# A change to a kernel

A Trainium2 kernel in raw Bass. Each change is traced through the code before it is run; then its result is given, and at the end why.

## The inputs

From the reference program:

~~~python
D_MODEL = 1024
BATCH = 1
SEQ = 256
DEPTH = 1
DEC_BATCH = 8
DEC_SEQ = 4
PAST_LEN = 2048
PAGE_SIZE = 128
D_PLE = 256
EPS = 1e-6
CONV_W = 4
W_LRU = D_MODEL
LRU_BLOCKS = 8
LRU_BW = W_LRU // LRU_BLOCKS
LRU_C = 8.0
D_INNER = 2 * D_MODEL
SSD_HEADDIM = 64
SSD_HEADS = D_INNER // SSD_HEADDIM
SSD_GROUPS = 8
SSD_HPG = SSD_HEADS // SSD_GROUPS
SSD_STATE = 128
SSD_GN = SSD_GROUPS * SSD_STATE
SSD_CONV_DIM = D_INNER + 2 * SSD_GN
SSD_CHUNK = 128
IN_COLS = 2 * W_LRU + D_INNER + SSD_CONV_DIM + SSD_HEADS + 2 * D_MODEL
N_EGROUPS = 4
EXP_PER_GROUP = 4
N_EXPERTS = N_EGROUPS * EXP_PER_GROUP
TOP_K = 2
D_FF_E = 512
kernel_name = 'hybrid_rglru_ssd_hmoe_step'
~~~

The reference program's inputs, by name, type and shape:

~~~text
x_prompt: float32 [1, 256, 1024]
x_sample: float32 [8, 4, 1024]
state_lru_h: float32 [1, 8, 1024]
state_lru_conv: float32 [1, 8, 3, 1024]
state_ssd: float32 [1, 8, 32, 64, 128]
state_ssd_conv: float32 [1, 8, 3, 4096]
p_prompt: float32 [1, 1, 256, 256]
p_sample: float32 [1, 8, 4, 256]
g_mix: float32 [1, 1024]
w_in: float32 [1, 1024, 10272]
lru_conv_w: float32 [1, 4, 1024]
lru_conv_b: float32 [1, 1024]
lru_wa: float32 [1, 8, 128, 128]
lru_ba: float32 [1, 1024]
lru_wx: float32 [1, 8, 128, 128]
lru_bx: float32 [1, 1024]
lru_lambda: float32 [1, 1024]
ssd_conv_w: float32 [1, 4, 4096]
ssd_conv_b: float32 [1, 4096]
ssd_dt_bias: float32 [1, 32]
ssd_A_log: float32 [1, 32]
ssd_D: float32 [1, 32]
ssd_norm_g: float32 [1, 2048]
w_br_lru: float32 [1, 1024, 1024]
w_br_ssd: float32 [1, 2048, 1024]
w_out: float32 [1, 1024, 1024]
g_ffn: float32 [1, 1024]
w_router_g: float32 [1, 1024, 4]
b_router_g: float32 [1, 4]
w_router_e: float32 [1, 1024, 16]
b_router_e: float32 [1, 16]
w1: float32 [1, 16, 1024, 512]
w3: float32 [1, 16, 1024, 512]
w2: float32 [1, 16, 512, 1024]
w_ple_proj: float32 [1, 256, 1024]
g_ple: float32 [1, 1024]
g_ple_gate: float32 [1, 1024]
w_ple_gate: float32 [1, 1024, 1024]
g_final: float32 [1024]
~~~

## The kernel

This version passes the check below. Parts that the changes do not touch are left out, as marked.

~~~python
from contextlib import ExitStack
import numpy as np
import concourse.bass as bass
from concourse import mybir
F32 = mybir.dt.float32
F32R = mybir.dt.float32r
I32 = mybir.dt.int32
ALU = mybir.AluOpType
ACT = mybir.ActivationFunctionType
AX = mybir.AxisListType
ds = bass.ds
P = 128
D = 1024
KC = D // P
NP = 256
NB, NT = 8, 4
NS = NB * NT
T = NP + NS
QC = 2
TOK = [(0, P), (P, P), (NP, NS)]
G = 8
H = 32
PAD = 3 + NP + NB * (3 + NT)
SMP = 3 + NP
CVW = PAD - 3
EPS = 1e-6
NE, NEG, EPG, FF = 16, 4, 4, 512
FC = FF // P
S = 64
XSTEPS = (2 * T - 1) // S
CPE = -(-T // S)
TB = 96
TK = [(0, TB), (TB, TB), (2 * TB, TB)]
BT = 4
SB = BT * S
LS = 2 * BT
NPR = 6
RING = 2 * NPR
WLOD = 256
LOD = 704
O_LRU, O_LGATE, O_Z, O_XS = 0, 1024, 2048, 4096
O_B, O_C, O_DT, O_GA, O_GB = 6144, 7168, 8192, 8224, 9248
IN_COLS = 10272
C_SW, C_SB, C_LW, C_NG, C_GMIX, C_GFFN, C_GPLE, C_GPG, C_GFIN, C_LB, C_BA, C_BX, C_LAM, C_END = (
    0, 128, 160, 192, 208, 216, 224, 232, 240, 248, 256, 264, 272, 280)
K_ID, K_TRI, K_NEG, K_TRIS, K_NEGS, K_BM, K_TIE, K_ONE = 0, 128, 256, 384, 416, 448, 456, 460
K_IOTA = 588
K_E64, K_D64, K_ROW, K_THR = K_IOTA + SB, K_IOTA + SB + 1, K_IOTA + SB + 2, K_IOTA + SB + 3
K_END = K_THR + CPE - 1
# ... lines 50 to 68 left out
    def __init__(self, sem, per=0, credit=0):
        self.sem, self.per, self.credit = sem, per, credit
    def at(self, g, k):
        return g * self.per + (k + self.credit)
class Chain:
    def __init__(self, eng, sem):
        self.eng, self.sem, self.base, self.k, self.g, self.per = eng, sem, 0, 0, 0, 0
    def enter(self, g, per):
        self.base += self.k
        self.g, self.per, self.k = g, per, 0
    def peel(self, g):
        self.g, self.k = g, 0
    def leave(self, steps):
        assert self.k == self.per, (self.k, self.per)
        self.base += steps * self.per
        self.g, self.per, self.k = 0, 0, 0
    def __call__(self, ins):
        self.k += 1
        ins.then_inc(self.sem, 1)
        self.eng.wait_ge(self.sem, self.g * self.per + (self.base + self.k))
    def tell(self, ins, sig, k):
        ins.then_inc(sig.sem, 1)
        self.eng.wait_ge(sig.sem, sig.at(self.g, k))
    def step(self, ins, steps, name):
        ins.then_inc(steps.sem, 1)
        self.eng.wait_ge(steps.sem, steps.at(name))
class Steps:
    def __init__(self, sem, names):
        self.sem, self.names = sem, list(names)
    def at(self, name):
        return self.names.index(name) + 1
def build(nc, a):
    with ExitStack() as ctx:
        def sb(name, shape):
            return ctx.enter_context(nc.sbuf_tensor(name, shape, F32))
        def sem(name):
            return ctx.enter_context(nc.semaphore(name))
        def sig(name, per=0, credit=0):
            return Signal(sem(name), per, credit)
        bank = [ctx.enter_context(nc.psum_tensor(f"bank{i}", [P, 512], F32)) for i in range(8)]
        bP, bT, bCB, bCU, bY, bYO = bank[0:2], bank[2], bank[3], bank[4], bank[5:7], bank[7]
        NSLOT = 12
        mixer, moe = ExitStack(), ExitStack()
        def sbm(name, shape):
            return mixer.enter_context(nc.sbuf_tensor(name, shape, F32))
        def sbe(name, shape, dt=F32):
            return moe.enter_context(nc.sbuf_tensor(name, shape, dt))
# ... lines 116 to 132 left out
        TT = sb("TT", [P, T])
# ... lines 134 to 136 left out
        steps = ctx.enter_context(nc.sbuf_tensor("steps", [1, NE + XSTEPS + 1], I32))
        whi = [mixer.enter_context(nc.sbuf_tensor(f"whi{i}", [P, D], F32R)) for i in range(2)]
        wlo = [mixer.enter_context(nc.sbuf_tensor(f"wlo{i}", [P, D], F32R)) for i in range(2)]
# ... lines 140 to 143 left out
        h_hi = mixer.enter_context(nc.sbuf_tensor("h_hi", [P, KC, T], F32R))
        h_lo = mixer.enter_context(nc.sbuf_tensor("h_lo", [P, KC, T], F32R))
# ... lines 146 to 149 left out
        TM = sbm("TM", [P, 3, 3, H])
# ... lines 151 to 165 left out
        br_lo = smalls.enter_context(nc.sbuf_tensor("br_lo", [P, 24, T], F32R))
# ... lines 167 to 175 left out
        AB = sbe("AB", [P, 2, 3])
# ... lines 177 to 183 left out
        br_hi = halves.enter_context(nc.sbuf_tensor("br_hi", [P, 24, T], F32R))
# ... lines 185 to 191 left out
        def wblk(s_):
            return wb[:, s_] if s_ < 6 else wb2[:, (s_ - 4) % 6]
        def wflat(s_):
            return wblk(s_).rearrange("p a b -> p (a b)")
        def wpair(m):
            if m < 3:
                return wb[:, 2 * m:2 * m + 2].rearrange("p u a b -> p (u a b)")
            if m < NPR:
                at = (2 * m - 4) % 6
                return wb2[:, at:at + 2].rearrange("p u a b -> p (u a b)")
            return (wb3a[:, m - NPR] if m < 8 else wb3[:, m - 8]).rearrange("p u a b -> p (u a b)")
# ... lines 203 to 237 left out
        XB = [0, 1, 2, 4, 5, 6, 7, 0]
        EB = [0, 1, 2, 4, 5, 6]
        R4 = [bT, bCB, bCU, bYO]
        bX, bG, bGT, bE = bank[0], bank[2], bank[3], bank[4]
        BACK = [bank[1], bank[5], bank[6], bank[7]]
        BR = UP = [(bP[0], bP[1]), (bY[0], bY[1])]
        BR_LO = [0, 4, 5, 1, 2, 3]
        def rv(o, n, pat=None, **kw):
            w = rt[:, o:o + n]
            return w.rearrange(pat, **kw) if pat else w
# ... lines 248 to 262 left out
        pe_pro = Steps(sem("pe_pro"), [f"x{k}" for k in range(KC)] + ["par", "hist", "rms", "dt", "atok", "cum", "tm"])
        act_pro = Steps(sem("act_pro"), [f"sq{k}" for k in range(KC)] + ["rs", "A"] + [f"hh{k}" for k in range(KC)] + ["z", "ln", "dte"])
        dve_pro = Steps(sem("dve_pro"), [f"x{k}" for k in range(KC)] + ["par", "hist"] + [f"hT{k}" for k in range(KC)]
                        + ["hl", "ax", "u", "soft", "aT", "atok", "cum", "dteT", "tm"])
        dve_ch, act_ch, pool_ch = sem("dve_ch"), sem("act_ch"), sem("pool_ch")
        w_large, w_small_dve, w_small_pool = sig("w_large", 10), sig("w_small_dve", 10), sig("w_small_pool", 10)
        projected = sig("projected", 10, 2)
        proj_free = sig("proj_free", 10, 2)
# ... lines 271 to 282 left out
        SN = [(bCU, CU_ready, CU_free, 5), (bT, T_ready, T_free, 9), (bCU, CU_ready, CU_free, 6), (bY[0], Y_ready, Y_free, 3)]
# ... lines 284 to 317 left out
        LAST = [bank[i] for i in (0, 5, 6, 7, 2, 3, 1, 4)]
# ... lines 319 to 338 left out
        BLOCKS = [(O_XS, 256), (O_XS + 128, 256), (O_B, 128), (O_C, 128), (O_LRU, 128),
                  (O_Z, 256), (O_Z + 128, 256), (O_LGATE, 128), (O_GA, 128), (O_GB, 128)]
        def branch_blocks(eng, split):
            with eng.Fori(0, 3) as i:
                for s in range(6):
                    split(i, s, (s + 2) % 6)
            for s in range(4):
                split(3, s, s + 2)
        block = ctx.enter_context(nc.Block())
        @block.sync
        def _(sp_):
# ... lines 350 to 370 left out
            def load(s, dst, src):
                if nload[s] > 0:
                    sp_.wait_ge(used[s], nload[s])
                eng.dma_start(dst, src).then_inc(landed[s], 16)
                nload[s] += 1
            for s in range(10):
                o, w = BLOCKS[s]
                if s >= 5:
                    sp_.wait_ge(w_small_dve.sem, w_small_dve.at(0, s - 4))
                    sp_.wait_ge(w_small_pool.sem, w_small_pool.at(0, s - 4))
                eng.dma_start(wblk(s % 5), w_in[:, :, o:o + P]).then_inc(landed[s % 5], 16)
            eng.dma_start(wg[:, 0, :], wa[:, 0, :]).then_inc(gate_landed, 16)
# ... lines 383 to 388 left out
            sp_.wait_ge(act_pro.sem, act_pro.at("dte"))
            sp_.wait_ge(dve_pro.sem, dve_pro.at("tm"))
            sp_.wait_ge(pe_pro.sem, pe_pro.at("tm"))
            for j in range(2):
                eng.dma_start(Sin[:, j], st_in[j * P:(j + 1) * P]).then_inc(sin_landed, 16)
            with sp_.Fori(1, G) as g:
                col1, col2, row2 = sp_.snap(g * 128), sp_.snap(g * 256), sp_.snap(g * 256 + P)
                for s in range(10):
                    o, w = BLOCKS[s]
                    col = {128: col1, 256: col2}[w]
                    sp_.wait_ge(w_small_dve.sem, w_small_dve.at(g, s - 4))
                    sp_.wait_ge(w_small_pool.sem, w_small_pool.at(g, s - 4))
                    if s == 4:
                        sp_.wait_ge(Y_ready.sem, Y_ready.at(g - 1, 1))
# ... lines 403 to 411 left out
            def branch(j, o, free):
                for s, src in ((o, w_lru[:, :, ds(j * P, P)]), (o + 1, w_ssd[:, 0:8, ds(j * P, P)]),
                               (o + 2, w_ssd[:, 8:16, ds(j * P, P)])):
                    free(s)
                    eng.dma_start(wblk(s), src).then_inc(landed[s], 16)
            def last_step(s):
                if s < 5:
                    sp_.wait_ge(w_small_dve.sem, w_small_dve.at(G, s - 4))
                    sp_.wait_ge(w_small_pool.sem, w_small_pool.at(G, s - 4))
            branch(0, 0, last_step)
            branch(1, 3, last_step)
# ... lines 423 to 428 left out
            for s in range(6, 10):
                eng.dma_start(wblk(s), w_out[:, :, (s - 6) * P:(s - 5) * P]).then_inc(landed[s], 16)
            sp_.wait_ge(w_small_dve.sem, w_small_dve.at(G, 2))
            sp_.wait_ge(w_small_pool.sem, w_small_pool.at(G, 2))
            with sp_.Fori(1, 4) as i:
                def split_before(s):
                    sp_.wait_ge(b_small_dve.sem, b_small_dve.at(i, s + 1 - 6))
                    sp_.wait_ge(b_small_pool.sem, b_small_pool.at(i, s + 1 - 6))
# ... lines 437 to 448 left out
            def expert_pair(i, e):
                if i < 4:
                    w, h = (w1, w3)[i % 2], i // 2
                    return w[e, :, 4 * h:4 * h + 4, :]
                return w2[e, :, 2 * (i - 4):2 * (i - 4) + 2, :]
            def pair_load(m, src):
                n = src.shape[1]
                eng.dma_start(wpair(m).rearrange("p (k f) -> p k f", k=n), src).then_inc(w_land[m], 16)
# ... lines 457 to 468 left out
            def pair_free(q, j, i):
                sp_.wait_ge(w_free.sem, w_free.at(q, 4 * j + (i // 2 + 1 if i < 4 else i - 1)))
# ... lines 471 to 492 left out
            eng.dma_start(a["new_lru_h_p"].rearrange("l b (c x) -> (l b c) x", x=P), lrowo[0:8, :]).then_inc(d_out, 16)
            eng.dma_start(a["new_lru_h_s"].rearrange("l b (c x) -> (l b c) x", x=P), lrowo[8:72, :]).then_inc(d_out, 16)
            sp_.wait_ge(dve_end.sem, dve_end.at("out5"))
            eng.dma_start(a["y_prompt"][0].rearrange("(c p) d -> p c d", p=P), yrow[:, 0:2, :]).then_inc(d_out, 16)
            eng.dma_start(a["y_sample"].rearrange("b t d -> (b t) d"), yrow[0:NS, 2, :]).then_inc(d_out, 16)
            sp_.wait_ge(d_out, 16 * 8)
            sp_.wait_ge(state_out, 16 * 3 * G + 1)
        @block.gpsimd
        def _(pool):
            eng = nc.gpsimd
            ch = Chain(pool, pool_ch)
            pool.sem_inc(stashed.sem, 5)
            pool.wait_ge(dve_pro.sem, dve_pro.at("tm"))
            pool.wait_ge(pe_pro.sem, pe_pro.at("tm"))
            def small(g, b):
                s = b % 10 % 5
                pool.wait_ge(w_large.sem, w_large.at(g, b + 1))
                eng.tensor_tensor(wlo[b % 2][:, WLOD:D], wflat(s)[:, WLOD:D], whi[b % 2][:, WLOD:D].bitcast(F32),
                                  ALU.subtract).then_inc(w_small_pool.sem, 1)
            small(0, 0)
            small(0, 1)
            with pool.Fori(0, G) as g:
                ch.enter(g, 5)
                for i, (src, at) in enumerate(((cstS, 2 * g), (cstS, 2 * g + 1), (cstS, g + 16), (cstS, g + 24), (cstL, g))):
                    pool.wait_ge(conv_done.sem, g * 5 + (i + 1))
                    pool.wait_ge(stashed.sem, g * 5 + (i + 1))
                    v = pads[i][:, SMP:PAD].rearrange("p (b r) -> p b r", r=7)[:, :, 0:3]
                    ch.tell(eng.tensor_copy(v, src[:, :, ds(at, 1)].rearrange("p (b r) o -> p b (r o)", r=3)), pad_hist, i + 1)
                pool.wait_ge(YO_ready.sem, YO_ready.at(g, 0))
                ch.tell(eng.tensor_tensor(Dg, cumT[:].unsqueeze(1).to_broadcast([H, 4, T]),
                                          cst[0:H, ds(g * 4, 4)].unsqueeze(2).to_broadcast([H, 4, T]), ALU.mult), dg_ready, 1)
                for i, (dst, at) in enumerate(((stS, 2 * g), (stS, 2 * g + 1), (stS, g + 16), (stS, g + 24), (stL, g))):
                    small(g, i + 2)
                    pool.wait_ge(proj_free.sem, proj_free.at(g, i + 1))
                    ch(eng.tensor_copy(dst[:, 0:3, ds(at, 1)].rearrange("p r o -> p (r o)"), pads[i][:, NP:NP + 3]))
                    v = pads[i][:, SMP:PAD].rearrange("p (b r) -> p b r", r=7)[:, :, 4:7]
                    ch.tell(eng.tensor_copy(dst[:, 3:27, ds(at, 1)].rearrange("p (b r) o -> p b (r o)", r=3), v), stashed, i + 1)
                small(g, 7)
                for c, (t0, n) in enumerate(TOK):
                    if c == 0:
                        pool.wait_ge(CU_free.sem, CU_free.at(g, 1))
                    else:
                        pool.wait_ge(diff_ready.sem, diff_ready.at(g, c))
                    t = tw[:, c, :] if c < 2 else tws[:]
                    m = cst[0:n, K_NEG:K_NEG + P] if c < 2 else cst[0:n, K_NEGS:K_NEGS + NS]
                    t4 = t.rearrange("p (h q) -> p h q", h=4)
                    ch.tell(eng.tensor_tensor(t4, t4, m.unsqueeze(1).to_broadcast([n, 4, n]), ALU.add), masked, c + 1)
                    pool.wait_ge(T_free.sem, T_free.at(g, c + 1))
                    ch.tell(eng.tensor_tensor(xdte[0:n, c, :].rearrange("p (h e) -> p h e", h=4),
                                              xdt[0:n, c, :].rearrange("p (h e) -> p h e", h=4),
# ... lines 543 to 548 left out
                small(g, 10)
                pool.wait_ge(CU_free.sem, CU_free.at(g, 3))
                for j in range(2):
                    pool.wait_ge(sin_landed, g * 32 + 32)
                    if j == 0:
                        pool.wait_ge(state_out, g * 48 + 1)
                    dec = ex[:, j, P + NT - 1:P + NS:NT]
                    ch.tell(eng.tensor_tensor(Snew[:, j], Sin[:, j], dec.unsqueeze(2).to_broadcast([P, NB, P]), ALU.mult), sdec_ready, j + 1)
                small(g, 11)
            ch.leave(G)
            def branch_small(i, s, slot):
                pool.wait_ge(b_large.sem, b_large.at(i, s + 3))
                eng.tensor_tensor(wlo[s % 2][:, LOD:D], wflat(slot)[:, LOD:D], whi[s % 2][:, LOD:D].bitcast(F32),
                                  ALU.subtract).then_inc(b_small_pool.sem, 1)
            pool.sem_inc(b_small_pool.sem, 6 + 2)
            branch_blocks(pool, branch_small)
            pool.wait_ge(br_small.sem, br_small.at(0, 6))
            pool.wait_ge(b_done.sem, b_done.at(3, 6))
            eng.memset(y_sb[:], 0.0).then_inc(y_ready.sem, 1)
            eng.memset(back[1][:], 0.0).then_inc(back_ready.sem, 1)
        @block.scalar
        def _(act):
# ... lines 571 to 578 left out
            for k in range(KC):
                act.wait_ge(dve_pro.sem, dve_pro.at(f"x{k}"))
                act_f(sq[:, k, :], xT[:, k, :], ACT.Square).then_inc(act_pro.sem, 1)
            act.wait_ge(pe_pro.sem, pe_pro.at("rms"))
            ch(act_f(rsP[:], bCB[:, 0:T], ACT.Ln, bias=EPS, scale=1.0 / D))
            ch.step(act_f(rsP[:], rsP[:], ACT.Exp, scale=-0.5), act_pro, "rs")
            act.wait_ge(d_small, 48)
            ch.step(act_f(Acol, hc[:, 1:2], ACT.Exp), act_pro, "A")
            for k in range(KC):
                act.wait_ge(dve_pro.sem, dve_pro.at(f"hT{k}"))
                act_f(h_hi[:, k, :], ya[:, k, :], ACT.Copy).then_inc(act_pro.sem, 1)
            def large(g, b):
                act.wait_ge(landed[b % 10 % 5], g * 32 + 16 * (1 + b // 5))
                act_f(whi[b % 2][:], wflat(b % 10 % 5), ACT.Copy).then_inc(w_large.sem, 1)
            large(0, 0)
            large(0, 1)
            act.wait_ge(dve_pro.sem, dve_pro.at("ax"))
            ch.step(act_f(sp[2], sp[1], ACT.Exp, scale=-1.0), act_pro, "z")
            act.wait_ge(dve_pro.sem, dve_pro.at("u"))
            ch.step(act_f(sp[4], sp[3], ACT.Ln), act_pro, "ln")
            act.wait_ge(dve_pro.sem, dve_pro.at("dteT"))
            ch.step(act_f(dteT, dteT, ACT.Exp), act_pro, "dte")
            act.sem_inc(proj_free.sem, 2)
            act.sem_inc(silu_done.sem, 4)
            act.sem_inc(T_free.sem, 1)
            act.sem_inc(CB_free.sem, 1)
            def samples(v):
                return v.rearrange("p (b t) -> p b t", t=NT)
            def new_tokens(v, r0):
                return v[:, SMP:PAD].rearrange("p (b r) -> p b r", r=7)[:, :, r0:r0 + NT]
            with act.Fori(0, G) as g:
                ch.enter(g, 11)
                def evac(i):
                    act.wait_ge(projected.sem, projected.at(g, i + 1))
                    large(g, i + 2)
                    act.wait_ge(conv_done.sem, conv_done.at(g, i + 1 - 5))
                    act.wait_ge(stashed.sem, stashed.at(g, i + 1 - 5))
                    ch(act_f(pads[i][:, 3:SMP], bP[i % 2][:, 0:NP], ACT.Copy))
                    ch.tell(act_f(new_tokens(pads[i], 3), samples(bP[i % 2][:, NP:T]), ACT.Copy), proj_free, i + 1)
                def silu(i):
                    act.wait_ge(conv_done.sem, conv_done.at(g, i + 1))
                    ch(act_f(xbc[i][:, 0:NP], cv[i % 2][:, 0:NP], ACT.Silu))
                    ch.tell(act_f(samples(xbc[i][:, NP:T]), new_tokens(cv[i % 2], 0), ACT.Silu), silu_done, i + 1)
                def decay(c):
                    act.wait_ge(masked.sem, masked.at(g, c + 1))
                    t = tw[:, c, :] if c < 2 else tws[:]
                    ch.tell(act_f(t, t, ACT.Exp), decay_ready, c + 1)
                def raw(i, dst):
                    act.wait_ge(projected.sem, projected.at(g, i + 1))
                    large(g, i + 2)
                    ch.tell(act_f(dst, bP[i % 2][:, 0:T], ACT.Copy), proj_free, i + 1)
                def from_T(k, dst, n):
                    act.wait_ge(T_ready.sem, T_ready.at(g, k))
                    ch.tell(act_f(dst, bT[:, 0:n], ACT.Copy), T_free, k)
# ... lines 633 to 643 left out
                for j in range(2):
                    act.wait_ge(projected.sem, projected.at(g, 6 + j))
                    large(g, 7 + j)
                    if j == 0:
# ... lines 648 to 654 left out
                def decay_rows(c):
                    n = TOK[c][1]
                    act.wait_ge(diff_ready.sem, diff_ready.at(g, c))
                    for h in range(2):
                        p = slice(64 * h, 64 * h + 64)
                        ins = act_f(ex[p, :, P * (c - 1):P * (c - 1) + n],
                                    bCU[p, 0:4 * n].rearrange("p (j h q) -> p j h q", j=2, h=2)[:, :, h, :], ACT.Exp)
                    ch.tell(ins, CU_free, c + 1)
# ... lines 663 to 690 left out
            def branch_large(i, s, slot):
                act.wait_ge(landed[slot], i * 16 + 16 * (2 * G * (slot < 5) + (s + 2) // 6 + 1))
                act.wait_ge(b_done.sem, b_done.at(i, s + 1))
                act_f(whi[s % 2][:], wflat(slot), ACT.Copy).then_inc(b_large.sem, 1)
            branch_blocks(act, branch_large)
            act.wait_ge(gates_ready, 2)
# ... lines 697 to 719 left out
            ch.step(act_f(rs2, rs2, ACT.Exp, scale=-0.5), act_mid, "ers")
            def hi(i):
                c, hf = i // 2, i % 2
                n = TB
                act.wait_ge(pe_mid.sem, pe_mid.at(f"ht{i}"))
                ch.step(act_f(htok[:, c, 512 * hf:512 * hf + 512], R4[i % 4][0:n, :], ACT.Copy), act_mid, f"hi{i}")
# ... lines 726 to 739 left out
            def x_out(u, n, b, dst):
                act.wait_ge(gathered.sem, n)
                act_f(dst[:, 2 * u:2 * u + 2, :].rearrange("p k s -> p (k s)"), b[:, :], ACT.Copy).then_inc(x_ready.sem, 1)
# ... lines 743 to 760 left out
            def square_x4(j):
                act.wait_ge(dve_end.sem, dve_end.at(f"x4_{j}"))
                ch.step(act_f(sq[:, j, :], xT[:, j, :], ACT.Square), act_end, f"sy{j}")
# ... lines 764 to 775 left out
        def _(dve):
            v = nc.vector
            ch = Chain(dve, dve_ch)
            for k in range(KC):
                dve.wait_ge(pe_pro.sem, pe_pro.at(f"x{k}"))
                v.tensor_copy(xT[:, k, :], bank[XB[k]][:, 0:T]).then_inc(dve_pro.sem, 1)
            dve.wait_ge(pe_pro.sem, pe_pro.at("par"))
            ch.step(v.tensor_copy(par[:], bank[4][:, 0:C_END]), dve_pro, "par")
            for i in range(5):
                ch(v.memset(pads[i][:, 0:3], 0.0))
            ch(v.memset(sp[0], 0.0))
            dve.wait_ge(pe_pro.sem, pe_pro.at("hist"))
            cs = cstS[:].rearrange("p a b -> p (a b)")
            ch(v.tensor_copy(cs[:, 0:512], bank[1][:, :]))
# ... lines 790 to 792 left out
            def norm(dst, src, col, r, steps, name):
                for k in range(KC):
                    v.scalar_tensor_tensor(out=dst[:, k, :], in0=src[:, k, :], scalar=par[:, col + k:col + k + 1],
                                           in1=r, op0=ALU.mult, op1=ALU.mult).then_inc(steps.sem, 1)
                assert steps.at(f"{name}{KC - 1}") == steps.at(f"{name}0") + KC - 1
# ... lines 798 to 803 left out
            def small(g, b):
                s = b % 10 % 5
                dve.wait_ge(w_large.sem, w_large.at(g, b + 1))
                v.tensor_tensor(wlo[b % 2][:, 0:WLOD], wflat(s)[:, 0:WLOD], whi[b % 2][:, 0:WLOD].bitcast(F32),
                                ALU.subtract).then_inc(w_small_dve.sem, 1)
            small(0, 0)
            small(0, 1)
            dve.wait_ge(pe_pro.sem, pe_pro.at("dt"))
            dve.wait_ge(d_small, 48)
            ch(v.tensor_scalar(sp[0][0:H, 0:T], bank[4][0:H, 0:T], hc[:, 0:1], None, ALU.add))
# ... lines 814 to 826 left out
            ch.step(v.tensor_scalar(aT, sp[0][0:H, 0:T], Acol, -1.0, ALU.mult, ALU.mult), dve_pro, "aT")
            dve.wait_ge(pe_pro.sem, pe_pro.at("atok"))
            ch(v.tensor_copy(Dt[:], bank[5][:, P:P + 16]))
            ch(v.tensor_copy(atok[:, 0:2, :].rearrange("p c h -> p (c h)"), bank[5][:, 0:2 * H]))
            ch.step(v.tensor_copy(atok[0:NS, 2, :], bank[5][0:NS, 2 * H:3 * H]), dve_pro, "atok")
            dve.wait_ge(pe_pro.sem, pe_pro.at("cum"))
            ch.step(v.tensor_copy(cumT[:], bank[6][0:H, 0:T]), dve_pro, "cum")
            for c in range(QC):
# ... lines 835 to 837 left out
            ch.step(v.tensor_tensor(dteT[:, NP:T].rearrange("p (b t) -> p b t", t=NT), ct[:, :, NT - 1:NT].to_broadcast([H, NB, NT]),
                                    ct, ALU.subtract), dve_pro, "dteT")
            dve.wait_ge(pe_pro.sem, pe_pro.at("tm"))
            tmb = bank[7][:, 0:9 * H].rearrange("p (k c h) -> p k c h", k=3, c=3)
            ch(v.tensor_copy(TM[:, :, 0:2, :].rearrange("p k c h -> p k (c h)"), tmb[:, :, 0:2, :].rearrange("p k c h -> p k (c h)")))
            ch.step(v.tensor_copy(TM[0:NS, :, 2, :], tmb[0:NS, :, 2, :]), dve_pro, "tm")
# ... lines 844 to 849 left out
            def new_tokens(w):
                return w[:, SMP:PAD].rearrange("p (b r) -> p b r", r=7)[:, :, 0:NT]
            def samples(w):
                return w.rearrange("p (b t) -> p b t", t=NT)
            with dve.Fori(0, G) as g:
# ... lines 855 to 874 left out
                def tokens(c):
                    n = TOK[c][1]
                    dve.wait_ge(T_ready.sem, T_ready.at(g, c + 1))
                    ch(v.tensor_tensor(xdt[0:n, c, :].rearrange("p (h e) -> p h e", h=4), bT[0:n, 0:256].rearrange("p (h e) -> p h e", h=4),
                                       TM[0:n, 0, c, ds(g * 4, 4)].unsqueeze(2).to_broadcast([n, 4, 64]), ALU.mult))
                    ch.tell(v.tensor_copy(btok[0:n, c, :], bT[0:n, 256:384]), T_free, c + 1)
                def diff(c):
                    n = TOK[c][1]
                    t = tw[:, c, :] if c < 2 else tws[:]
                    dve.wait_ge(CU_ready.sem, CU_ready.at(g, c + 1))
                    ins = v.tensor_tensor(t.rearrange("p (h q) -> p h q", h=4), bCU[0:n, 0:4 * n].rearrange("p (h q) -> p h q", h=4),
                                          TM[0:n, 1, c, ds(g * 4, 4)].unsqueeze(2).to_broadcast([n, 4, n]), ALU.subtract)
                    ch.tell(ins, CU_free, 1) if c == 0 else ch.tell(ins, diff_ready, c)
                def weights(c):
                    t0, n = TOK[c]
                    t = tw[:, c, :] if c < 2 else tws[:]
                    dve.wait_ge(decay_ready.sem, decay_ready.at(g, c + 1))
                    dve.wait_ge(CB_ready.sem, CB_ready.at(g, 1))
                    t4 = t.rearrange("p (h q) -> p h q", h=4)
                    ch.tell(v.tensor_tensor(t4, t4, bCB[0:n, t0:t0 + n].unsqueeze(1).to_broadcast([n, 4, n]), ALU.mult), W_ready, c + 1)
# ... lines 895 to 943 left out
                def new_states(k):
                    j, hf = k // 2, k % 2
                    b, ready, free, n = SN[k]
                    dve.wait_ge(ready.sem, ready.at(g, n))
                    dve.wait_ge(sdec_ready.sem, sdec_ready.at(g, j + 1))
                    t = Snew[:, j, 4 * hf:4 * hf + 4, :].rearrange("p b n -> p (b n)")
                    ch.tell(v.tensor_tensor(t, t, b[:, :], ALU.add), free, n)
# ... lines 951 to 953 left out
                ch(v.tensor_tensor(yb[:, ds(2 * g, 2), P:T], yb[:, ds(2 * g, 2), P:T], yot, ALU.add))
                dve.wait_ge(proj_free.sem, proj_free.at(g, 7))
                ch.tell(v.tensor_tensor(yb[:, ds(2 * g, 2), :], yb[:, ds(2 * g, 2), :], zs[:], ALU.mult), y_done, 1)
                small(g, 11)
# ... lines 958 to 980 left out
                def branch_small(s):
                    dve.wait_ge(b_large.sem, b_large.at(i, s + 3))
                    slot = (s + 2) % 6
                    v.tensor_tensor(wlo[s % 2][:, 0:LOD], wflat(slot)[:, 0:LOD], whi[s % 2][:, 0:LOD].bitcast(F32),
                                    ALU.subtract).then_inc(b_small_dve.sem, 1)
# ... lines 986 to 994 left out
            def merge(i, jj):
                dve.wait_ge(gates_ready, 2)
                dve.wait_ge(b_done.sem, b_done.at(i, 3 * jj + 3))
                ch(v.tensor_tensor(u[:], BR[jj][0][:, 0:T], ga[:, ds(2 * i + jj, 1), :].rearrange("p o t -> p (o t)"), ALU.mult))
                ch(v.tensor_tensor(ii[:], BR[jj][1][:, 0:T], gb[:, ds(2 * i + jj, 1), :].rearrange("p o t -> p (o t)"), ALU.mult))
                ch.tell(v.tensor_tensor(mg[:, ds(2 * i + jj, 1), :].rearrange("p o t -> p (o t)"), u[:], ii[:], ALU.add), br_done, jj + 1)
# ... lines 1001 to 1015 left out
            def first_max(oh, x, m):
                ch(v.tensor_reduce(m, x, AX.X, ALU.max))
                ch(v.tensor_tensor(oh, x, bc(m, 4), ALU.is_equal))
                ch(v.tensor_tensor(oh, oh, tie, ALU.mult))
                ch(v.tensor_reduce(r_m2, oh, AX.X, ALU.max))
                ch(v.tensor_tensor(oh, oh, bc(r_m2, 4), ALU.is_equal))
# ... lines 1022 to 1075 left out
            iota = cst[0:TB, K_IOTA:K_IOTA + SB]
            def match_slots(last):
                for c in range(3):
                    ch(v.tensor_scalar(eA[:, c, :], iota, AB[0:TB, 0, c:c + 1], None, ALU.is_equal))
                for c in range(3):
                    ch(v.scalar_tensor_tensor(out=pick[:, c, :], in0=iota, scalar=AB[0:TB, 1, c:c + 1], in1=eA[:, c, :],
                                              op0=ALU.is_equal, op1=ALU.add))
                last(v.tensor_scalar(AB[0:TB], AB[0:TB], -float(SB), None, ALU.add))
# ... lines 1084 to 1133 left out
        def _(pe):
# ... lines 1135 to 1137 left out
            for k in range(KC):
                if k == 7:
                    pe.wait_ge(dve_pro.sem, dve_pro.at("x0"))
                for c, (t0, n) in enumerate(TOK):
                    ins = tr(bank[XB[k]][:, t0:t0 + n], xrow[0:n, c, k * P:(k + 1) * P], ident[0:n, 0:n])
                ins.then_inc(pe_pro.sem, 1)
            pe.wait_ge(d_par, 16 * 13)
            pe.wait_ge(dve_pro.sem, dve_pro.at("x3"))
            for t, n in enumerate((P, P, 24)):
                ins = tr(bank[4][:, t * P:t * P + n], prow[0:n, t, :], ident[0:n, 0:n])
            ins.then_inc(pe_pro.sem, 1)
            pe.wait_ge(d_row, 48)
            for t in range(4):
# ... lines 1151 to 1153 left out
            for t in range(2):
                tr(bank[2][:, 256 + 96 * t:352 + 96 * t], lrow[0:96, t, :], ident[0:96, 0:96])
            tr(bank[2][:, 448:512], hrow[0:64], ident[0:64, 0:64]).then_inc(pe_pro.sem, 1)
            def rms(b, src, steps, names, order=range(KC)):
                for n, k in enumerate(order):
                    if names:
                        pe.wait_ge(names[0].sem, names[0].at(f"{names[1]}{k}"))
                    ins = mm(b[:, 0:T], ones, src[:, k, :], start=(n == 0), stop=(n == KC - 1))
                ins.then_inc(steps.sem, 1)
            rms(bCB, sq, pe_pro, (act_pro, "sq"))
            pe.wait_ge(d_wdt, 16)
            for k in range(KC):
                pe.wait_ge(dve_pro.sem, dve_pro.at(f"hT{k}"))
                ins = mm(bank[4][0:H, 0:T], wdt[:, k, :], ya[:, k, :], start=(k == 0), stop=(k == KC - 1))
            ins.then_inc(pe_pro.sem, 1)
            pe.wait_ge(dve_pro.sem, dve_pro.at("aT"))
            for c, (t0, n) in enumerate(TOK):
                tr(bank[5][0:n, c * H:(c + 1) * H], aT[:, t0:t0 + n], ident[0:H, 0:H])
            for h in range(2):
                ins = mm(bank[5][64 * h:64 * h + 64, P:P + 16], hc[:, 2:3].to_broadcast([H, 64]), ident[0:H, h:H:2], start=True, stop=True)
            ins.then_inc(pe_pro.sem, 1)
            pe.wait_ge(dve_pro.sem, dve_pro.at("atok"))
            for c, (t0, n) in enumerate(TOK):
                m = tri if c < 2 else cst[0:NS, K_TRIS:K_TRIS + NS]
                ins = mm(bank[6][0:H, t0:t0 + n], atok[0:n, c, :], m, start=True, stop=True)
            ins.then_inc(pe_pro.sem, 1)
            pe.wait_ge(act_pro.sem, act_pro.at("dte"))
            for i, src in enumerate((sp[0][0:H, 0:T], cumT[:], dteT)):
                for c, (t0, n) in enumerate(TOK):
                    ins = tr(bank[7][0:n, (3 * i + c) * H:(3 * i + c + 1) * H], src[:, t0:t0 + n], ident[0:H, 0:H])
            ins.then_inc(pe_pro.sem, 1)
            pe.wait_ge(dve_pro.sem, dve_pro.at("tm"))
            pe.sem_inc(YO_ready.sem, 1)
            pe.wait_ge(dve_pro.sem, dve_pro.at("hl"))
            pe.sem_inc(projected.sem, 2)
            with pe.Fori(0, G) as g:
                def proj(i):
                    pe.wait_ge(w_small_dve.sem, w_small_dve.at(g, i + 1))
                    pe.wait_ge(w_small_pool.sem, w_small_pool.at(g, i + 1))
                    pe.wait_ge(proj_free.sem, proj_free.at(g, i - 1))
                    for k in range(KC):
                        hi, lo = (t[i % 2][:, k * P:(k + 1) * P] for t in (whi, wlo))
                        mm(bP[i % 2][:, 0:T], hi, h_hi[:, k, :], start=(k == 0), stop=False)
                        mm(bP[i % 2][:, 0:T], hi, h_lo[:, k, :], start=False, stop=False)
                        ins = mm(bP[i % 2][:, 0:T], lo, h_hi[:, k, :], start=False, stop=(k == KC - 1))
                    ins.then_inc(projected.sem, 1)
                def token_major(c):
                    t0, n = TOK[c]
                    pe.wait_ge(T_free.sem, T_free.at(g, c))
                    for i in range(3):
                        ins = tr(bT[0:n, i * P:(i + 1) * P], xbc[i][:, t0:t0 + n], ident)
                    ins.then_inc(T_ready.sem, 1)
                def cum_rows(c):
                    t0, n = TOK[c]
                    pe.wait_ge(CU_free.sem, CU_free.at(g, c))
                    mm(bCU[:, 0:4 * n].rearrange("p (h q) -> p h q", h=4), cst[0:H, K_ONE:K_ONE + P], Dg[:, :, t0:t0 + n],
                       start=True, stop=True).then_inc(CU_ready.sem, 1)
                def y_diag(c):
                    t0, n = TOK[c]
                    pe.wait_ge(W_ready.sem, W_ready.at(g, c + 1))
                    w = (tw[:, c, :] if c < 2 else tws[:]).rearrange("p (h q) -> p h q", h=4)
                    for j in range(2):
                        for h in range(2):
                            ins = mm(bY[j][64 * h:64 * h + 64, t0:t0 + n], xdt[0:n, c, (2 * j + h) * 64:(2 * j + h + 1) * 64],
                                     w[:, 2 * j + h, :], start=True, stop=True)
                    return ins
                def state_T(j, hf):
                    k = 5 + 2 * j + hf
                    if j == 0 and hf == 0:
                        pe.wait_ge(sin_landed, g * 32 + 32)
                    pe.wait_ge(T_free.sem, T_free.at(g, k - 1))
                    for b in range(4):
                        ins = tr(bT[:, b * P:(b + 1) * P], Sin[:, j, 4 * hf + b, :], ident)
                    ins.then_inc(T_ready.sem, 1)
                def y_state(j):
                    pe.wait_ge(T_free.sem, T_free.at(g, 6 + 2 * j))
                    for b in range(NB):
                        ins = mm(bYO[:, j * 160 + P + NT * b:j * 160 + P + NT * b + NT], sT[:, b, :],
                                 xbc[3][:, NP + NT * b:NP + NT * b + NT], start=True, stop=True)
                    return ins
                def new_states(k):
                    j, hf = k // 2, k % 2
                    b, ready, free, n = SN[k]
                    pe.wait_ge(free.sem, free.at(g, n - 1))
                    mm(b[:, :], xdte[0:NS, 2, j * P:(j + 1) * P], Bm[:, 4 * hf:4 * hf + 4, :].rearrange("p b n -> p (b n)"),
                       start=True, stop=True).then_inc(ready.sem, 1)
                for i in range(6):
                    proj(i)
                pe.wait_ge(silu_done.sem, silu_done.at(g, 4))
                pe.wait_ge(CB_free.sem, CB_free.at(g, 0))
                for c, (t0, n) in enumerate(TOK):
                    ins = mm(bCB[0:n, t0:t0 + n], xbc[2][:, t0:t0 + n], xbc[3][:, t0:t0 + n], start=True, stop=True)
                ins.then_inc(CB_ready.sem, 1)
                token_major(0)
                pe.wait_ge(dg_ready.sem, dg_ready.at(g, 1))
                cum_rows(0)
                proj(6)
                pe.wait_ge(gate_landed, g * 32 + 32)
                pe.wait_ge(conv_done.sem, conv_done.at(g, 5))
                pe.wait_ge(Y_free.sem, Y_free.at(g, 0))
                mm(bY[0][:, 0:T], wg[:, 0, :], u[:], start=True, stop=True)
                mm(bY[1][:, 0:T], wg[:, 1, :], u[:], start=True, stop=True).then_inc(Y_ready.sem, 1)
                token_major(1)
                cum_rows(1)
                proj(7)
                token_major(2)
                cum_rows(2)
                proj(8)
                pe.wait_ge(xdte_ready.sem, xdte_ready.at(g, 1))
                pe.wait_ge(T_free.sem, T_free.at(g, 3))
                mm(bT[:, 0:256], btok[:, 0, :], xdte[:, 0, :], start=True, stop=True).then_inc(T_ready.sem, 1)
                pe.wait_ge(Y_free.sem, Y_free.at(g, 1))
                y_diag(0)
                state_T(0, 0)
                y_diag(1)
                pe.wait_ge(YO_free.sem, YO_free.at(g, 0))
                for j in range(2):
                    mm(bYO[:, 160 * j:160 * j + P], sprev[:, j * P:(j + 1) * P], xbc[3][:, P:2 * P], start=True, stop=True)
                state_T(0, 1)
                y_diag(2).then_inc(Y_ready.sem, 1)
                pe.wait_ge(xdte_ready.sem, xdte_ready.at(g, 3))
                pe.wait_ge(CU_free.sem, CU_free.at(g, 3))
                for j in range(2):
                    for c in range(QC):
                        ins = mm(bCU[:, 256 * j + P * c:256 * j + P * (c + 1)], xdte[:, c, j * P:(j + 1) * P], btok[:, c, :],
                                 start=True, stop=True)
                ins.then_inc(CU_ready.sem, 1)
                y_state(0)
                state_T(1, 0)
                pe.wait_ge(bm_ready.sem, bm_ready.at(g, 1))
                new_states(0)
                state_T(1, 1)
                proj(9)
                y_state(1).then_inc(YO_ready.sem, 1)
                for k in range(1, 4):
                    new_states(k)
                pe.wait_ge(sq_ready.sem, sq_ready.at(g, 1))
                for j in range(2):
                    ins = mm(bCB[:, 0:T], ones, tw[:, j, 0:T], start=(j == 0), stop=(j == 1))
                ins.then_inc(CB_ready.sem, 1)
            pe.wait_ge(lru_tail.sem, lru_tail.at(G - 1, 1))
            def branch_matmuls(i, first):
                for s in range(6):
                    jj, t = s // 3, s % 3
                    if t == 0:
                        pe.wait_ge(br_done.sem, br_done.at(i, jj - 1))
                    pe.wait_ge(b_small_dve.sem, b_small_dve.at(i, s + 1))
                    pe.wait_ge(b_small_pool.sem, b_small_pool.at(i, s + 1))
                    out = BR[jj][t > 0][:, 0:T]
                    for k in range(KC):
                        if first and s < 3 and k % 4 == 0:
                            pe.wait_ge(br_large.sem, br_large.at(0, 2 * t + k // 4 + 1))
                        for w in (whi, wlo):
                            mm(out, w[s % 2][:, k * P:(k + 1) * P], br_hi[:, 8 * t + k, :], start=(k == 0 and w is whi and t < 2), stop=False)
                    for k in range(KC):
                        if first and s < 3 and k % 4 == 0:
                            pe.wait_ge(br_small.sem, br_small.at(0, 2 * t + k // 4 + 1))
                        ins = mm(out, whi[s % 2][:, k * P:(k + 1) * P], br_lo[:, 4 * BR_LO[2 * t + k // 4] + k % 4, :], start=False,
                                 stop=(k == KC - 1 and t != 1))
                    ins.then_inc(b_done.sem, 1)
            pe.wait_ge(w_small_dve.sem, w_small_dve.at(G, 2))
            pe.wait_ge(w_small_pool.sem, w_small_pool.at(G, 2))
            branch_matmuls(0, True)
            with pe.Fori(1, 4) as i:
# ... lines 1318 to 1367 left out
            def tokens_T(i):
                c, hf = i // 2, i % 2
                t0, n = TK[c]
                for k in range(4):
                    ins = tr(R4[i % 4][0:n, k * P:(k + 1) * P], hT[:, 4 * hf + k, t0:t0 + n], ident)
                ins.then_inc(pe_mid.sem, 1)
# ... lines 1374 to 1380 left out
            for i in range(4, 6):
                pe.wait_ge(act_mid.sem, act_mid.at(f"hi{i - 4}"))
                tokens_T(i)
            for i in range(2):
                pe.wait_ge(act_mid.sem, act_mid.at(f"hi{2 + i}"))
                for c, (t0, n) in enumerate(TK):
                    ins = mm((bank[4], bank[7])[i][:, t0:t0 + n], wAB[0:n, i, c:c + 1].to_broadcast([n, P]), ident[0:n, 0:n],
                             start=True, stop=True)
            ins.then_inc(pe_mid.sem, 1)
            pe.wait_ge(dve_mid.sem, dve_mid.at("count"))
            mm(bY[1][0:NE, T:T + 1], tri[0:NE, 0:NE], rX[:, 8:9], start=True, stop=True).then_inc(pe_mid.sem, 1)
            pe.wait_ge(dve_mid.sem, dve_mid.at("end"))
            mm(bY[1][0:1, 320:320 + XSTEPS], ones[0:NE, 0:1], rX[:, 0:XSTEPS], start=True, stop=True)
            mm(bY[1][0:1, 330:331], ones[0:NE, 0:1], rX[:, 8:9], start=True, stop=True).then_inc(pe_mid.sem, 1)
            pe.wait_ge(dve_mid.sem, dve_mid.at("slots"))
            for c, (t0, n) in enumerate(TK):
# ... lines 1397 to 1403 left out
            def gather(k, b):
                for c in range(3):
                    ins = mm(b[:, SB * (k % 2):SB * (k % 2) + SB], htok[:, c, k * P:(k + 1) * P], pick[:, c, :],
                             start=(c == 0), stop=(c == 2))
                return ins
            def put_back(p, banks):
                for h in range(2):
                    r = slice(S * h, S * h + S)
                    ins = mm(banks[h][:, 0:T], y_sb[r, p * P:(p + 1) * P], back_now[r, :], start=True, stop=True)
                ins.then_inc(cmb_ready.sem, 1)
# ... lines 1414 to 1491 left out
_INS = ["x_prompt", "x_sample", "state_lru_h", "state_lru_conv", "state_ssd", "state_ssd_conv", "p_prompt", "p_sample",
# ... lines 1493 to 1496 left out
_OUTS = [("y_prompt", (1, NP, D)), ("y_sample", (NB, NT, D)), ("new_lru_h_p", (1, 1, D)), ("new_lru_conv_p", (1, 1, 3, D)),
         ("new_ssd_p", (1, 1, H, 64, P)), ("new_ssd_conv_p", (1, 1, 3, 4096)), ("new_lru_h_s", (1, NB, D)),
         ("new_lru_conv_s", (1, NB, 3, D)), ("new_ssd_s", (1, NB, H, 64, P)), ("new_ssd_conv_s", (1, NB, 3, 4096))]
def kernel(**inputs):
# ... lines 1501 to 1506 left out
    for name in _INS + ["constants"]:
        x = constants() if name == "constants" else _np.ascontiguousarray(inputs[name])
        arrays[f"in_{name}"] = x
        aps[name] = nc.dram_tensor(f"in_{name}", x.shape, _mybir.dt.from_np(x.dtype), kind="ExternalInput").ap()
    for name, shape in _OUTS:
        aps[name] = nc.dram_tensor(f"out_{name}", shape, _mybir.dt.float32, kind="ExternalOutput").ap()
# ... lines 1513 to 1516 left out
~~~

## The check

Each version is built for the chip and then run in the instruction-level simulator with its race detector on. The run must end, and the outputs must be finite and agree with the reference within bounds. A version can fail by a data race, a semaphore race, a deadlock, NaN or inf, wrong values, a read of memory that it has not written, or a refusal by the build. The simulator fills memory that was never written with NaN and refuses most reads of bytes that still belong to an earlier tile.

## Change 1, to the kernel above

~~~diff
--- before.py
+++ after.py
@@ -502,8 +502,6 @@
             eng = nc.gpsimd
             ch = Chain(pool, pool_ch)
             pool.sem_inc(stashed.sem, 5)
-            pool.wait_ge(dve_pro.sem, dve_pro.at("tm"))
-            pool.wait_ge(pe_pro.sem, pe_pro.at("tm"))
             def small(g, b):
                 s = b % 10 % 5
                 pool.wait_ge(w_large.sem, w_large.at(g, b + 1))
@@ -511,6 +509,8 @@
                                   ALU.subtract).then_inc(w_small_pool.sem, 1)
             small(0, 0)
             small(0, 1)
+            pool.wait_ge(dve_pro.sem, dve_pro.at("tm"))
+            pool.wait_ge(pe_pro.sem, pe_pro.at("tm"))
             with pool.Fori(0, G) as g:
                 ch.enter(g, 5)
                 for i, (src, at) in enumerate(((cstS, 2 * g), (cstS, 2 * g + 1), (cstS, g + 16), (cstS, g + 24), (cstL, g))):
@@ -592,13 +592,13 @@
                 act_f(whi[b % 2][:], wflat(b % 10 % 5), ACT.Copy).then_inc(w_large.sem, 1)
             large(0, 0)
             large(0, 1)
+            act.sem_inc(proj_free.sem, 2)
             act.wait_ge(dve_pro.sem, dve_pro.at("ax"))
             ch.step(act_f(sp[2], sp[1], ACT.Exp, scale=-1.0), act_pro, "z")
             act.wait_ge(dve_pro.sem, dve_pro.at("u"))
             ch.step(act_f(sp[4], sp[3], ACT.Ln), act_pro, "ln")
             act.wait_ge(dve_pro.sem, dve_pro.at("dteT"))
             ch.step(act_f(dteT, dteT, ACT.Exp), act_pro, "dte")
-            act.sem_inc(proj_free.sem, 2)
             act.sem_inc(silu_done.sem, 4)
             act.sem_inc(T_free.sem, 1)
             act.sem_inc(CB_free.sem, 1)
@@ -1166,6 +1166,20 @@
                 pe.wait_ge(dve_pro.sem, dve_pro.at(f"hT{k}"))
                 ins = mm(bank[4][0:H, 0:T], wdt[:, k, :], ya[:, k, :], start=(k == 0), stop=(k == KC - 1))
             ins.then_inc(pe_pro.sem, 1)
+            def proj(g, i):
+                pe.wait_ge(w_small_dve.sem, w_small_dve.at(g, i + 1))
+                pe.wait_ge(w_small_pool.sem, w_small_pool.at(g, i + 1))
+                pe.wait_ge(proj_free.sem, proj_free.at(g, i - 1))
+                for k in range(KC):
+                    hi, lo = (t[i % 2][:, k * P:(k + 1) * P] for t in (whi, wlo))
+                    mm(bP[i % 2][:, 0:T], hi, h_hi[:, k, :], start=(k == 0), stop=False)
+                    mm(bP[i % 2][:, 0:T], hi, h_lo[:, k, :], start=False, stop=False)
+                    ins = mm(bP[i % 2][:, 0:T], lo, h_hi[:, k, :], start=False, stop=(k == KC - 1))
+                ins.then_inc(projected.sem, 1)
+            pe.wait_ge(dve_pro.sem, dve_pro.at("hl"))
+            pe.sem_inc(projected.sem, 2)
+            proj(0, 0)
+            proj(0, 1)
             pe.wait_ge(dve_pro.sem, dve_pro.at("aT"))
             for c, (t0, n) in enumerate(TOK):
                 tr(bank[5][0:n, c * H:(c + 1) * H], aT[:, t0:t0 + n], ident[0:H, 0:H])
@@ -1184,19 +1198,7 @@
             ins.then_inc(pe_pro.sem, 1)
             pe.wait_ge(dve_pro.sem, dve_pro.at("tm"))
             pe.sem_inc(YO_ready.sem, 1)
-            pe.wait_ge(dve_pro.sem, dve_pro.at("hl"))
-            pe.sem_inc(projected.sem, 2)
-            with pe.Fori(0, G) as g:
-                def proj(i):
-                    pe.wait_ge(w_small_dve.sem, w_small_dve.at(g, i + 1))
-                    pe.wait_ge(w_small_pool.sem, w_small_pool.at(g, i + 1))
-                    pe.wait_ge(proj_free.sem, proj_free.at(g, i - 1))
-                    for k in range(KC):
-                        hi, lo = (t[i % 2][:, k * P:(k + 1) * P] for t in (whi, wlo))
-                        mm(bP[i % 2][:, 0:T], hi, h_hi[:, k, :], start=(k == 0), stop=False)
-                        mm(bP[i % 2][:, 0:T], hi, h_lo[:, k, :], start=False, stop=False)
-                        ins = mm(bP[i % 2][:, 0:T], lo, h_hi[:, k, :], start=False, stop=(k == KC - 1))
-                    ins.then_inc(projected.sem, 1)
+            def group(g, last):
                 def token_major(c):
                     t0, n = TOK[c]
                     pe.wait_ge(T_free.sem, T_free.at(g, c))
@@ -1237,8 +1239,8 @@
                     pe.wait_ge(free.sem, free.at(g, n - 1))
                     mm(b[:, :], xdte[0:NS, 2, j * P:(j + 1) * P], Bm[:, 4 * hf:4 * hf + 4, :].rearrange("p b n -> p (b n)"),
                        start=True, stop=True).then_inc(ready.sem, 1)
-                for i in range(6):
-                    proj(i)
+                for i in range(2, 6):
+                    proj(g, i)
                 pe.wait_ge(silu_done.sem, silu_done.at(g, 4))
                 pe.wait_ge(CB_free.sem, CB_free.at(g, 0))
                 for c, (t0, n) in enumerate(TOK):
@@ -1247,7 +1249,7 @@
                 token_major(0)
                 pe.wait_ge(dg_ready.sem, dg_ready.at(g, 1))
                 cum_rows(0)
-                proj(6)
+                proj(g, 6)
                 pe.wait_ge(gate_landed, g * 32 + 32)
                 pe.wait_ge(conv_done.sem, conv_done.at(g, 5))
                 pe.wait_ge(Y_free.sem, Y_free.at(g, 0))
@@ -1255,10 +1257,10 @@
                 mm(bY[1][:, 0:T], wg[:, 1, :], u[:], start=True, stop=True).then_inc(Y_ready.sem, 1)
                 token_major(1)
                 cum_rows(1)
-                proj(7)
+                proj(g, 7)
                 token_major(2)
                 cum_rows(2)
-                proj(8)
+                proj(g, 8)
                 pe.wait_ge(xdte_ready.sem, xdte_ready.at(g, 1))
                 pe.wait_ge(T_free.sem, T_free.at(g, 3))
                 mm(bT[:, 0:256], btok[:, 0, :], xdte[:, 0, :], start=True, stop=True).then_inc(T_ready.sem, 1)
@@ -1283,14 +1285,21 @@
                 pe.wait_ge(bm_ready.sem, bm_ready.at(g, 1))
                 new_states(0)
                 state_T(1, 1)
-                proj(9)
+                proj(g, 9)
                 y_state(1).then_inc(YO_ready.sem, 1)
+                if not last:
+                    proj(g + 1, 0)
                 for k in range(1, 4):
                     new_states(k)
                 pe.wait_ge(sq_ready.sem, sq_ready.at(g, 1))
                 for j in range(2):
                     ins = mm(bCB[:, 0:T], ones, tw[:, j, 0:T], start=(j == 0), stop=(j == 1))
                 ins.then_inc(CB_ready.sem, 1)
+                if not last:
+                    proj(g + 1, 1)
+            with pe.Fori(0, G - 1) as g:
+                group(g, False)
+            group(G - 1, True)
             pe.wait_ge(lru_tail.sem, lru_tail.at(G - 1, 1))
             def branch_matmuls(i, first):
                 for s in range(6):
~~~

### Trace

1. The hunks, in order.
   - Pool: the two waits for `dve_pro` "tm" and `pe_pro` "tm" move below `small(0, 0)` and `small(0, 1)`. Touched: `wlo[0/1][:, 256:1024]`, `w_small_pool`.
   - Scalar: `act.sem_inc(proj_free.sem, 2)` moves ahead of the "ax" wait.
   - Tensor prologue: `proj(g, i)` is hoisted. The "hl" wait, `sem_inc(projected.sem, 2)`, `proj(0, 0)` and `proj(0, 1)` now precede the "aT" wait. Banks 0 and 1.
   - Tensor loop: the body becomes `group(g, last)`, starting at projection 2. `proj(g + 1, 0)` follows `y_state(1)`, and `proj(g + 1, 1)` follows the second `bCB` product. `Fori(0, G - 1)` runs g = 0..6, and group 7 is emitted with a Python integer.

2. Pool hunk. `small(0, 0)` reads `wflat(0)` and `whi[0]` and writes `wlo[0][:, 256:1024]`. Its own wait is `w_large >= 1`, met by `large(0, 0)`, which itself waited for `landed[0] >= 16`. Block 1 likewise needs 2 and uses slot 1. Does any removed order protect these bytes? `wlo` has its own named allocation. Vector writes columns 0:256 of the same tiles at the same early point, also behind `w_large` alone. Pool writes the other columns. The first code on Pool that reads prologue results (`cstS`, `cumT`) still follows both "tm" waits. Closed.

3. Weight reuse at the start. `large(0, 2)` overwrites `whi[0]`. It sits behind `projected.at(0, 1)` = 3 in `evac(0)`. The count reaches 3 only after `proj(0, 0)`, which had waited for both small counts to reach 1. Vector and Pool have therefore finished reading `whi[0]`, and Tensor has finished with it too. `small(0, 2)` waits `w_large >= 3`, so `wlo[0]` is covered by the same chain. Closed.

4. Scalar hunk. `proj(0, 0)` waits `proj_free.at(0, -1)` = 0 + (-1 + 2) = 1, and `proj(0, 1)` waits for 2. The moved increment gives exactly 2. Had it stayed below "dte", it would have waited on "dteT", which needs "cum", and so on Tensor work now behind `proj`: a cycle. The move avoids that. Other waiters use `at(0, 1)` = 3 or more, which needs a real evacuation. All increments of `proj_free` come from Scalar, so no wait is met by a different source. Closed.

5. Prologue cycle check.
   - Tensor produces "dt" before the new code, then waits "hl". The step names put "hl" after the eight `hT` steps and before "ax". The lines that compute it are partly left out. Its inputs are Scalar's `h_hi` copies, which need only the `hT` steps.
   - Scalar then performs `large(0, 0)` and `large(0, 1)` with no Tensor dependency.
   - Vector performs its two `small` calls before waiting for "dt". Pool performs its own two at once.
   - Sync loads blocks 0 to 4 without a small wait in the printed loop.
   - Both projections can finish, and Tensor then reaches "aT". Vector's "aT" needs "z" and "ln", which Scalar reaches. No wait returns to Tensor's later code. Closed.

6. Banks 0 and 1 in the prologue. Bank 0 held x0 and x7, bank 1 held x1 and history rows. Vector copied x0..x7 and then read `bank[1][:, :]` before its "hist" step. "hl" is a later value of the same `dve_pro` counter, incremented on completion, so those reads are over. After "hl" the printed accesses use banks 4, 5, 6 and 7, and `rms` used bank 3 earlier. The Trainium skill's PSUM page says collisions are per bank and quadrant, so simultaneous Vector reads of bank 4 are harmless to writes in 0 and 1. Lines 844 to 849 are left out; no printed line shows them reading bank 0 or 1. Closed on the printed lines.

7. Operands of the early projections. `h_lo` is covered by "hl". `h_hi` was written by Scalar and needed by Vector for the low part; the old loop also relied on "hl" for it, with other Scalar waits ahead. Does the path still hold? The "hl" code is left out, but the low half is a difference from the rounded high half, so its producer must wait for Scalar. In addition, `proj(0, 0)` waits for `w_small`, which follows `w_large`, whose increments Scalar issues after all eight `hh` copies; the Trainium skill calls the Scalar queue strict FIFO. Closed.

8. `projected`. `sem_inc` adds 2, then `proj(0, 0)` gives 3 and `proj(0, 1)` gives 4. Group 0 adds projections 2..9, reaching 12, then `proj(1, 0)` gives 13 = `at(1, 1)`. Middle, g = 3: `proj(4, 0)` gives 43 = 40 + 3. Last: group 6 emits `proj(7, 0)` = 73 and `proj(7, 1)` = 74; group 7 ends at 82, and nothing extra follows. All eighty projections occur once. Closed.

9. Bank and weight reuse across groups. `proj(g + 1, 0)` waits `proj_free.at(g + 1, -1)` = 10g + 11 = `at(g, 9)`, the evacuation of projection 8, the last user of bank 0. `proj(g + 1, 1)` waits 10g + 12, the evacuation of projection 9 from bank 1. `SN`, `bY`, `bYO`, `bT`, `bCB` and `bCU` use banks 2 to 7. The small waits are 10g + 11 and 10g + 12, which are blocks 10 and 11. `large(g + 1, 2)` waits for `projected.at(g + 1, 1)`, so `whi[0]` cannot be overwritten early. Closed.

10. Can `proj(g + 1, 0)` deadlock, being ahead of `new_states(1..3)`? It needs `raw(8)` and the two `small(g, 10)`. `large(g, 10)` follows `projected.at(g, 9)`, already past. Sync's block 0 of g + 1 waits 10(g + 1) - 4, that is `small(g, 5)`, before its s == 4 wait. On Pool `small(g, 10)` stands before the `CU_free`, `sin_landed` and `state_out` waits. On Vector its place is in left-out lines: a place after a `new_states(1)` call would close a cycle, but no printed line shows that. Scalar's `raw(8)` place is also left out. Open only there.

11. `proj(g + 1, 1)` needs Vector `small(g, 11)`, printed right after `y_done`, with no printed wait on a later Tensor event. Pool's needs `sdec` work, whose `CU_free.at(g, 3)` belongs to the earlier `cum_rows(2)`. Tensor has by then done `new_states(1..3)` and the `bCB` product. Closed.

12. Peeling. `group` forms only semaphore values from `g` and uses fixed slices; `(g + 1) * 10 + k` is the same arithmetic as `at(g - 1, 1)` in Sync. With g = 7 every value is an integer, e.g. `sin_landed` 256. The branch phase still waits `w_small.at(G, 2)` = 82, and no projection consumes blocks 80 and 81. Closed.

13. Forecast: a pass. The riskiest new access is `proj(g + 1, 0)` writing bank 0 inside group g, closed by `pe.wait_ge(proj_free.sem, proj_free.at(g, i - 1))`. The remaining doubt is a deadlock through the unprinted place of Vector's `small(g, 10)`.

Verdict before the run: it passes the check (chance of passing: 84 in 100).

### Result

The version passed the check. It also gave the right result on a Trainium2 chip.

## Why change 1 passed

A near version deadlocked:

~~~text
DeadlockException: Deadlock detected!
simulate(): machine quiescent with 44 timeline(s) still parked — deadlock:
  core 0 I-1209: parked on SemWait { wait: SyncWait { sync_type: semaphore, id: 138, ant_name: Some("dve_pro"), wait_mode: sem_ge_imm, wait_value: Some(26), wait_reg: None }, receive_overhead_ns: 8 }
  core 0 I-2056: parked on SemWait { wait: SyncWait { sync_type: semaphore, id: 136, ant_name: Some("pe_pro"), wait_mode: sem_ge_imm, wait_value: Some(13), wait_reg: None }, receive_overhead_ns: 7 }
[cut]
~~~

From that version to this one:

~~~diff
--- before.py
+++ after.py
@@ -593,4 +593,5 @@
             large(0, 0)
             large(0, 1)
+            act.sem_inc(proj_free.sem, 2)
             act.wait_ge(dve_pro.sem, dve_pro.at("ax"))
             ch.step(act_f(sp[2], sp[1], ACT.Exp, scale=-1.0), act_pro, "z")
@@ -599,5 +600,4 @@
             act.wait_ge(dve_pro.sem, dve_pro.at("dteT"))
             ch.step(act_f(dteT, dteT, ACT.Exp), act_pro, "dte")
-            act.sem_inc(proj_free.sem, 2)
             act.sem_inc(silu_done.sem, 4)
             act.sem_inc(T_free.sem, 1)
~~~

Two projections now run in the Tensor prologue, so the place most likely to break is their credit. `proj(0, 0)` waits for `proj_free.at(0, -1)`, which is 0 + (-1 + 2) = 1, and `proj(0, 1)` waits for 2. The line that keeps this right is `act.sem_inc(proj_free.sem, 2)`, now placed after `large(0, 1)` and before the "ax" wait. Nothing before it on Scalar needs the later Tensor steps.

In the near version that increment stood after the "dte" step. The message shows one wait for `dve_pro` 26. Counting the names of `dve_pro`, 26 is "dteT", the Scalar wait just above the old increment. It shows another for `pe_pro` 13, which is "atok"; the printed wait of that value is Vector's. Tensor produces "atok" only after `proj(0, 1)`. So Scalar waits for Vector, Vector for Tensor, and Tensor, likely parked in `proj(0, 0)` on `proj_free` >= 1 (its line is cut), for Scalar.

The rule comes from the code: a credit must be issued before its issuer waits on anything behind the consumer. In the kernel before the change the projections came after "tm", so the late increment was harmless. The rotated loop balances too: `proj(g + 1, 0)` waits for 10g + 11, the evacuation of projection 8.

The trace in hindsight. The forecast was right. Step 4 decided it: it derived the credits 1 and 2, and described the cycle that the near version then met. Vector parked at "atok", one Tensor step before the "cum" that step 4 names on the way to "dteT"; the cycle is the same. Step 10 left open where Vector's `small(g, 10)` and Scalar's evacuation of projection 8 stand; the passing run shows that they close no cycle. Steps 5, 6 and 7 rested partly on left-out lines for the "hl" code and for lines 844 to 849, and the run met no fault there.

To carry over. When work is hoisted ahead of the prologue steps that used to precede it, check that every credit it waits on is issued before its issuer waits, directly or through another engine, on anything now queued behind the hoisted work.
